# A change to a kernel

A Trainium2 kernel in raw Bass. Each change is traced through the code before it is run; then its result is given, and at the end why.

## The inputs

From the reference program:

~~~python
D_MODEL = 1024
BATCH = 1
SEQ = 256
DEPTH = 2
GRID_W = 64
CTX_LEN = 256
EPS = 1e-6
A_HEADS = 4
A_HEAD_DIM = 128
A_WIDTH = A_HEADS * A_HEAD_DIM
SHORT_CONV_W = 5
DELTA_CHUNK = 64
B_Q_HEADS = 8
B_KV_HEADS = 2
B_HEAD_DIM = 64
B_GROUP = B_Q_HEADS // B_KV_HEADS
B_WIDTH = B_Q_HEADS * B_HEAD_DIM
B_KV_WIDTH = B_KV_HEADS * B_HEAD_DIM
ROPE_AXIS_PAIRS = B_HEAD_DIM // 4
ROPE_THETA = 10000.0
Q_BLOCK = 128
OFF_Z_A = 3 * A_WIDTH
OFF_BA_A = OFF_Z_A + A_WIDTH
OFF_Q_B = OFF_BA_A + 4 * A_HEADS
OFF_K_B = OFF_Q_B + B_WIDTH
OFF_V_B = OFF_K_B + B_KV_WIDTH
HYB_IN_WIDTH = OFF_V_B + B_KV_WIDTH
MIX_WIDTH = A_WIDTH + B_WIDTH
CONF_WIDTH = D_MODEL
CONF_KERNEL = 31
FFN_HIDDEN = ((8 * D_MODEL + 3 * 256 - 1) // (3 * 256)) * 256
N_EVEN = (DEPTH + 1) // 2
N_ODD = DEPTH // 2
F32 = jnp.float32
DEPTH_2 = 4
N_MIXERS = 3
ALPHA = (2.0 * DEPTH_2) ** 0.25
BETA = (8.0 * DEPTH_2) ** -0.25
LN_EPS = 1e-5
HEAD_NORM_EPS = 1e-6
HGRN_EXPAND = 128
HGRN_DK = HGRN_EXPAND
def setup_inputs(seed=0):
    out = dict(first_inputs(seed))
    for name, value in second_inputs(seed + 1).items():
        if name != "x":
            out[name + "_2"] = value
    return out
def setup_inputs(seed=0):
    import zlib
    import numpy as np
    out = dict(_drawn_inputs(seed))
    spreads = {}
    factors = {'g_ffn_post': 2.836,
     'hyb_out_norm': 3.832,
     'hyb_q_norm': 8.0,
     'hyb_k_norm': 8.0,
     'conf_b_in': 8.0,
     'conf_dw_b': 5.493,
     'conf_ln_g': 3.162,
     'conf_ln_b': 8.0,
     'conf_b_out': 5.935,
     'hgrn_norm_w_2': 8.0,
     'hgrn_lb_logits_2': 6.299,
     'mlstm_norm_w_2': 8.0,
     's5_a_re_2': 64.0,
     's5_a_im_2': 63.272,
     's5_log_dt_2': 64.0,
     's5_b_re_2': 64.0,
     's5_b_im_2': 64.0,
     's5_c_re_2': 64.0,
     's5_c_im_2': 64.0}
    for name, (base, spread) in spreads.items():
        noise = np.random.default_rng([zlib.crc32(name.encode()), seed]).standard_normal(out[name].shape)
        drawn = base * np.exp(spread * noise) if base else spread * noise
        out[name] = __import__('jax').numpy.asarray(drawn.astype(out[name].dtype))
    for name, factor in factors.items():
        out[name] = (out[name] * factor).astype(out[name].dtype)
    return out
~~~

## The kernel

This version passes the check below. Parts that the changes do not touch are left out, as marked.

~~~python
from contextlib import ExitStack
import numpy as np
import concourse.bass as bass
from concourse import mybir
F32 = mybir.dt.float32
F32R = mybir.dt.float32r
U32 = mybir.dt.uint32
ALU = mybir.AluOpType
ACT = mybir.ActivationFunctionType
AXX = mybir.AxisListType.X
P = 128
D = 1024
KC = D // P
T = 256
# ... lines 15 to 17 left out
COND = 6 * D // P
SLAB = 2048
SLAB_TILES = SLAB // P
RING = 5
SPLITS = 2
# ... lines 23 to 43 left out
ALPHA = 8.0 ** 0.25
# ... lines 45 to 78 left out
class Signal:
    def __init__(self, sem):
        self.sem, self.count = sem, 0
    def events(self, n):
        first = self.count + 1
        self.count += n
        return [(self.sem, first + i) for i in range(n)]
# ... lines 86 to 90 left out
    def link(self, ins):
        self.count += 1
        ins.then_inc(self.sem, 1)
        self.eng.wait_ge(self.sem, self.count)
# ... lines 95 to 101 left out
        self.ap, self.before, self.full, self.free = ap, before, full, free
class Weights:
    def __init__(self, ring, parts, loaded, used, rounded, split):
        self.ring, self.parts, self.loaded, self.used = ring, parts, loaded, used
        self.rounded, self.split_done = rounded, split
# ... lines 107 to 113 stand in the diff
            self.split_slabs += range(first, first + n)
        self.count += n
        return first
    def next(self, pe):
# ... lines 118 to 120 left out
        if i in self.split_slabs:
            s = self.split_slabs.index(i)
            pe.wait_ge(self.split_done, s + 1)
            return self.parts[:, s % SPLITS, 0, :], self.parts[:, s % SPLITS, 1, :]
        pe.wait_ge(self.loaded[i % RING], 16 * (i // RING + 1))
        return self.ring[:, i % RING, :],
    def free(self, i):
# ... lines 128 to 144 stand in the diff
            s = self.split_to
            i = self.split_slabs[s]
            for half in range(2):
                cols = slice(half * SLAB // 2, (half + 1) * SLAB // 2)
                dve.wait_ge(self.rounded, 2 * s + half + 1)
                ins = dve.tensor_tensor(self.parts[:, s % SPLITS, 1, cols], self.ring[:, i % RING, cols],
                                        self.parts[:, s % SPLITS, 0, cols].bitcast(F32), ALU.subtract)
            ins.then_inc(self.split_done, 1)
            self.split_to += 1
    def matmul(self, pe, *args, **kw):
        mm = pe.matmul(*args, **kw)
        if self.release:
            mm.then_inc(self.used, 1)
            self.release = False
        return mm
    def product(self, pe, out, w, x, start, stop):
# ... lines 161 to 164 left out
class Core:
    def __init__(self, nc, ctx, vec_dram, const_dram):
# ... lines 167 to 175 left out
        self.h = sb("residual", [P, KC, T])
# ... lines 177 to 182 left out
        with nc.sbuf_tensor("work", [P, self.work_n], F32) as work:
            self.work = work
        self.x_parts = sb("input_parts", [P, 2, KC, T], F32R)
# ... lines 186 to 191 left out
        self.loaded = [sem(f"slab_loaded{i}") for i in range(RING)]
        self.used = sem("slab_used")
# ... lines 194 to 200 left out
        self.jobs = 0
        self.counters = {}
        self.sem = sem
        self.weights = Weights(self.ring, weight_parts, self.loaded, self.used, sem("slab_rounded"),
                               sem("slab_split"))
        self.vec_dram, self.const_dram = vec_dram, const_dram
        self.root_free = None
        self.h_ready = None
    def counter(self, name):
        if name not in self.counters:
            self.counters[name] = Signal(self.sem(name))
        return self.counters[name]
    def job(self, free=None):
        b = self.jobs % BANKS
        self.jobs += 1
        job = Job(self.psum[:, b, :], self.last_free[b], self.bank_full[b].event(),
                  free or self.bank_free[b].event())
        self.last_free[b] = job.free
        return job
# ... lines 220 to 222 left out
        job = Job(self.psum[:, b, :], self.last_free[b], None, free)
# ... lines 224 to 227 left out
    def v(self, name, i=0, n=1, rows=P):
        at = VEC_AT[name][0] + i
        return self.vec[0:rows, at:at + n]
# ... lines 231 to 245 left out
def over_chunks(ap, n):
    return ap.unsqueeze(1).broadcast_to([ap.shape[0], n, ap.shape[1]])
# ... lines 248 to 273 left out
        self.k.h_ready = [(self.k.consts_loaded, 64)] * KC
        self.k.parts_ready = None
# ... lines 276 to 302 left out
def add_bias(k, dve, layer, first, n):
    bias = k.v("b_mod", layer * COND + first, n).unsqueeze(2).broadcast_to([P, n, 2])
    return dve.tensor_tensor(k.mods[layer][:, first:first + n, :],
                             mod_columns(k, layer, first, n).rearrange("p (n c) -> p n c", c=2), bias, ALU.add)
def gain(k, dve, layer, i, part, name, cond, add):
# ... lines 308 to 320 left out
        self.jobs = [k.job(e) for e in self.taken]
# ... lines 322 to 335 left out
        for j, job in enumerate(self.jobs):
# ... lines 337 to 345 left out
        for j, job in enumerate(self.jobs):
# ... lines 347 to 359 left out
class BackgroundModulation:
# ... lines 361 to 363 left out
        self.full = core.counter("background_row").events(len(self.work))
# ... lines 365 to 370 left out
        core.background = self
# ... lines 372 to 377 left out
    def fill(self, pe, pieces, last=None):
        k = self.k
        last = len(self.work) if last is None else last
        while pieces and self.at < 2 * last:
            i, half = divmod(self.at, 2)
# ... lines 383 to 396 left out
    def take(self, act, pieces, last=None):
# ... lines 398 to 413 left out
def root_inverse(act, chain, out, sums, eps, free=None):
# ... lines 415 to 420 left out
    return act.activation(out, out, ACT.Exp, scale=-0.5)
# ... lines 422 to 425 left out
def split_normed(k, dve, out, parts, x, gain, shift, hi_ready, ready, out_ready=None):
# ... lines 427 to 437 left out
    def __init__(self, core, x, x_ready, out, gain, shift, split=False, sq_at=AT_SQ):
        self.x, self.x_ready, self.out, self.gain, self.shift = x, x_ready, out, gain, shift
        self.split, self.sq_at = split, sq_at
# ... lines 441 to 443 left out
        self.sq = k.area(self.sq_at, KC, T)
        self.rs = k.area(AT_RS, T)
        self.squared = k.counter("squared").events(KC)
        self.job = k.job()
        self.root = k.counter("root_ready").event()
        self.next_slab = k.weights.count
# ... lines 450 to 490 left out
class OutProjection(Stage):
    def __init__(self, core, x, x_ready, chunks, rms_gain=None, bias=None, ln=None, glu=False, split=False):
        self.x, self.x_ready, self.chunks = x if isinstance(x, tuple) else (x,), x_ready, chunks
        self.split = split
        self.rms_gain, self.bias, self.ln, self.glu = rms_gain, bias, ln, glu
# ... lines 496 to 499 left out
        self.sq = k.area(AT_SQ, KC, T)
        self.rs = k.area(AT_RS, T)
        self.gate = k.area(AT_RS, 2, T)
        self.y_ready = k.counter("y_ready_act" if self.ln is None else "y_ready").events(KC)
# ... lines 504 to 515 left out
        self.root = k.counter("root_ready").event()
        slabs = (2 if self.glu else 1) * self.chunks * KC // SLAB_TILES
        self.slab0 = k.weights.reserve(slabs, len(self.x) == 2)
        self.next_slab = k.weights.count
        self.last_slab = [self.slab0 + (j + 1) * slabs // len(self.out_jobs) - 1 +
                          (1 if (j + 1) * slabs % len(self.out_jobs) else 0) for j in range(len(self.out_jobs))]
        self.h_new = k.counter("residual_ready").events(KC)
# ... lines 523 to 529 left out
        k.h_ready = self.h_new
# ... lines 531 to 549 left out
        for j, job in enumerate(self.out_jobs):
# ... lines 551 to 567 left out
    def scalar(self, act):
# ... lines 569 to 606 left out
        if self.split:
            act.wait_ge(*self.scaled)
            gain, shift = (k.v(n, self.ln * KC, KC) for n in ("ln_g", "ln_b"))
            round_normed(act, self.parts[0], self.y, gain, shift, self.hi_ready)
    def vector(self, dve):
        k = self.k
        if self.ln is None:
# ... lines 614 to 621 left out
            if self.split:
                for c in range(KC):
                    dve.wait_ge(*self.hi_ready[c])
                    dve.tensor_tensor(self.parts[1][:, c, :], k.h[:, c, :], self.parts[0][:, c, :].bitcast(F32),
                                      ALU.subtract).then_inc(self.parts_ready[c][0], 1)
                dve.wait_ge(*self.parts_ready[-1])
            return
        if self.glu:
            for c, job in enumerate(self.out_jobs):
                k.weights.split_through(dve, self.last_slab[c] + 1)
                dve.wait_ge(*self.gated[c])
                dve.tensor_tensor(self.y[:, c, :], job.ap[:, 0:T], self.gate[:, c % 2, :], ALU.mult)\
                   .then_inc(self.gate_used[c][0], 1)
                dve.wait_ge(*self.gate_used[c])
                dve.scalar_tensor_tensor(self.y[:, c, :], k.h[:, c, :], ALPHA, self.y[:, c, :], ALU.mult, ALU.add)\
                   .then_inc(self.y_ready[c][0], 1)
        else:
            for j, job in enumerate(self.out_jobs):
                k.weights.split_through(dve, self.last_slab[j] + 1)
                dve.wait_ge(*job.full)
                for t in range(2):
                    c = 2 * j + t
                    dve.scalar_tensor_tensor(self.y[:, c, :], k.h[:, c, :], ALPHA, job.ap[:, t * T:(t + 1) * T],
                                             ALU.mult, ALU.add).then_inc(self.y_ready[c][0], 1)
        dve.wait_ge(*self.sum_job.full)
        dve.tensor_copy(self.rs, self.sum_job.ap[:, 0:T]).then_inc(self.sum_job.free[0], 1)
        dve.wait_ge(*self.sum_job.free)
        dve.tensor_tensor(self.y, self.y, over_chunks(self.rs, KC), ALU.subtract).then_inc(self.centred[0], 1)
        dve.wait_ge(*self.root)
        gain, shift = (k.v(n, self.ln * KC, KC) for n in ("ln_g", "ln_b"))
        if self.split:
            dve.tensor_tensor(self.y, self.y, over_chunks(self.rs, KC), ALU.mult).then_inc(self.scaled[0], 1)
            dve.wait_ge(*self.scaled)
# ... lines 655 to 657 left out
        for c in range(KC):
            dve.tensor_scalar(k.h[:, c, :], self.y[:, c, :], gain[:, c:c + 1], shift[:, c:c + 1],
                              ALU.mult, ALU.add).then_inc(self.h_new[c][0], 1)
        dve.wait_ge(*self.h_new[-1])
LATE = 4
EXP_LN = "natural_log_exp_and_others"
class NormedProjection(Stage):
    def __init__(self, core, x, x_ready, chunks, ln, glu=False, split=False):
        self.x, self.x_ready, self.chunks = x if isinstance(x, tuple) else (x,), x_ready, chunks
        self.ln, self.glu, self.split = ln, glu, split
        super().__init__(core)
    def setup(self):
        k = self.k
        self.y, self.sq = k.area(AT_Y, KC, T), k.area(AT_SQ, KC, T)
        self.rs, self.mean_sq = k.area(AT_RS, T), k.area(AT_RS + T, T)
        self.gate = k.area(AT_RS, 2, T)
        self.late_sum, self.shift = k.area(AT_HID, T), k.area(AT_HID + T, T)
        self.h_old = k.h_ready
        self.groups = [(c,) for c in range(KC)] if self.glu else [(0, 1), (2, 3), (4, 5), (6,), (7,)]
# ... lines 677 to 684 stand in the diff
            self.gated = k.counter("out_gate").events(KC)
            self.gate_used = k.counter("out_gate_used").events(KC)
        slabs = (2 if self.glu else 1) * self.chunks * KC // SLAB_TILES
        self.slab0 = k.weights.reserve(slabs, len(self.x) == 2)
        self.next_slab = k.weights.count
        per = (2 if self.glu else 1) * self.chunks
        self.last_slab = [self.slab0 + -(-per * (g[-1] + 1) // SLAB_TILES) - 1 for g in self.groups]
        self.out_jobs = []
        for g in self.groups:
            c = g[-1]
# ... lines 695 to 703 stand in the diff
            self.parts_ready = k.counter("normed_ready").events(KC)
            k.parts_ready = self.parts_ready
        k.h_ready = self.h_new
        self.root_free, k.root_free = k.root_free, self.h_new[-1]
    def columns(self, pe, out, n, pause=None):
        k = self.k
        for c in range(self.chunks):
# ... lines 711 to 719 left out
            if n == 0:
                pe.wait_ge(*self.x_ready[c])
# ... lines 722 to 725 left out
    def early_sums(self, pe):
        k = self.k
        begin(pe, self.mean_job)
        pe.wait_ge(*self.sum_ready)
        pe.matmul(self.mean_job.ap[:, 0:T], k.c("mean"), self.late_sum, start=True, stop=False)
        begin(pe, self.var_job)
        pe.wait_ge(*self.sq_ready)
        pe.matmul(self.var_job.ap[:, 0:T], k.c("mean"), self.sq[:, 0, :], start=True, stop=False)
    def tensor(self, pe):
        k = self.k
        for g, job in zip(self.groups, self.out_jobs):
            begin(pe, job)
            for i, c in enumerate(g):
# ... lines 739 to 746 left out
                if c == LATE:
                    begin(pe, self.shift_job)
                    pe.wait_ge(*self.shift_sum)
                    pe.matmul(self.shift_job.ap[:, 0:T], k.c("mean"), self.sq[:, 0, :], start=True, stop=True)                      .then_inc(self.shift_job.full[0], 1)
        pe.wait_ge(*self.y_late[-1])
        pe.matmul(self.mean_job.ap[:, 0:T], k.c("mean"), self.y[:, KC - 1, :], start=False, stop=True)          .then_inc(self.mean_job.full[0], 1)
        pe.wait_ge(*self.squared[-1])
        pe.matmul(self.var_job.ap[:, 0:T], k.c("mean"), self.sq[:, KC - 1, :], start=False, stop=True)          .then_inc(self.var_job.full[0], 1)
    def square(self, act, i, first, n):
        act.wait_ge(*(self.moved if first == 0 else self.y_late[first + n - 1 - LATE]))
# ... lines 757 to 808 stand in the diff
            if g[0] == KC - 2:
                chain.link(dve.tensor_tensor(self.late_sum, y[:, 4, :], y[:, 5, :], add))
                dve.wait_ge(*self.squared[1])
# ... lines 812 to 828 stand in the diff
                    dve.wait_ge(*job.full)
                if c >= LATE:
# ... lines 831 to 837 stand in the diff
                dve.tensor_tensor(sq[:, 0, :], sq[:, 0, :], sq[:, 1, :], add).then_inc(self.shift_sum[0], 1)
            if g[0] == KC - 2:
# ... lines 840 to 882 stand in the diff
        super().__init__(core)
    def setup(self):
        k = self.k
        self.hid = k.area(AT_HID_NEW, 2, T)
        self.parts = k.hid_parts[:, 0], k.hid_parts[:, 1]
        self.slab0 = k.weights.reserve(FC, True)
# ... lines 889 to 892 left out
        self.jobs = [k.job(self.whole[0])]
        self.up_job = k.claim(self.whole[0])
        self.jobs += [k.job(free) for free in self.whole[1:]]
    def tensor(self, pe):
        k = self.k
        for j, job in enumerate(self.jobs):
# ... lines 899 to 904 left out
            if j == 0:
                begin(pe, self.up_job)
                for c in range(KC):
                    pe.wait_ge(*self.x_ready[c])
# ... lines 909 to 916 left out
        for j, job in enumerate(self.jobs):
# ... lines 918 to 922 left out
    def vector(self, dve):
        for j, job in enumerate(self.jobs):
# ... lines 925 to 931 left out
            dve.tensor_tensor(lo, hid, hi.bitcast(F32), ALU.subtract).then_inc(self.ready[j][0], 1)
# ... lines 933 to 937 left out
SPLIT_MIXERS = ("hgrn0", "hgrn1", "mlstm")
# ... lines 939 to 965 left out
class HybridProjection(Stage):
# ... lines 967 to 987 left out
        self.jobs = [k.job(free) for free in self.taken]
# ... lines 989 to 997 left out
        self.squared = k.counter("head_squared").events(len(self.heads))
# ... lines 999 to 1004 left out
        self.rs = [k.area(at, x.shape[1]) for at, (x, _, _) in zip(starts, self.heads)]
        self.batches = [(range(0, 8), k.area(0, starts[8])), (range(8, 13), k.area(starts[8], starts[13] - starts[8]))]
        self.root_exp = k.counter("head_root").events(2)
        self.sq = k.area(starts[-1], 2, T2)
# ... lines 1009 to 1016 left out
        for job, name in zip(self.gate_jobs, ("hyb_beta_w", "hyb_g_w")):
# ... lines 1018 to 1022 left out
        for n, (job, (_, tokens, _)) in enumerate(zip(self.jobs, self.chunks)):
# ... lines 1024 to 1044 left out
    def scalar(self, act):
# ... lines 1046 to 1058 left out
        k.act.link(act.activation(self.g_abs, self.g_abs, ACT.Exp, scale=-1.0))
        act.activation(self.g_abs, self.g_abs, ACT.Ln, bias=k.eps[0:8, 2:3]).then_inc(self.gate_exp[0], 1)
# ... lines 1061 to 1065 left out
        for n, (job, (x, tokens, kind)) in enumerate(zip(self.jobs, self.chunks)):
# ... lines 1067 to 1079 left out
        for i, (x, _, scale) in enumerate(self.heads):
# ... lines 1081 to 1089 left out
            act.activation(self.rs[i], self.sum_jobs[i].ap[:, 0:n], ACT.Ln, bias=k.eps[:, 0:1],
                           scale=scale).then_inc(self.log_ready[i][0], 1)
# ... lines 1092 to 1095 left out
    def vector(self, dve):
        k = self.k
        chain = k.dve
# ... lines 1099 to 1124 left out
        for i, (x, _, _) in enumerate(self.heads):
            n = x.shape[1]
            dve.wait_ge(*self.root_exp[0 if i < 8 else 1])
            gain = (P ** -0.5 if i < 4 else 1.0) if i < 8 else k.v("hyb_q_norm" if i < 12 else "hyb_k_norm")
# ... lines 1129 to 1141 left out
class HybridAttention(Stage):
# ... lines 1143 to 1167 left out
    def tensor(self, pe):
# ... lines 1169 to 1175 left out
        for u in range(len(self.units) + 1):
            if u < len(self.units):
                j, half, t = self.units[u]
# ... lines 1179 to 1201 left out
    def scalar(self, act):
# ... lines 1203 to 1206 left out
        for u in range(len(self.units) + 1):
            if u < len(self.units):
# ... lines 1209 to 1211 left out
                act.activation(self.probs[:, u % 2, :], self.score_jobs[u].ap[:, :], ACT.Exp,
                               bias=k.cols[:, 1, u:u + 1], scale=0.125, accum_out=k.cols[:, 2, u:u + 1])\
# ... lines 1214 to 1225 left out
    def vector(self, dve):
        k = self.k
        for u in range(len(self.units) + 1):
# ... lines 1229 to 1237 left out
            if u >= 2 and u % 2 == 0:
                m = u // 2 - 1
                j, half, _ = self.units[u - 1]
# ... lines 1241 to 1248 left out
        self.job = k.job(self.turned)
# ... lines 1250 to 1286 left out
class Delta(Stage):
# ... lines 1288 to 1312 left out
        self.x_ready = k.counter("inverse_x").events(4 * len(LEVELS))
# ... lines 1314 to 1354 left out
        for i, (job, src) in enumerate(zip(self.tok_jobs, (self.kf, self.kf, self.vf, self.vf))):
# ... lines 1356 to 1457 left out
        for i, job in enumerate(self.tok_jobs):
# ... lines 1459 to 1493 left out
    def vector(self, dve):
        k, s, chain = self.k, self.seq, self.k.dve
# ... lines 1496 to 1551 left out
        for g, (d, t) in enumerate(self.groups):
            last = (P - 1) * (1 - d)
# ... lines 1554 to 1615 left out
        self.squared = k.counter("readout_squared").events(TT)
        self.o = k.area(H_K, TT, A_HEADS, P)
        self.sq = k.area(H_V, TT, A_HEADS, P)
        self.jobs = k.take(TT)
        self.root = k.counter("readout_root").events(TT)
# ... lines 1621 to 1676 left out
DVE_TAPS = CONV_C - PE_TAPS
class ConformerIn(Stage):
    def __init__(self, core, x, x_ready):
        self.x, self.x_ready = x, x_ready
# ... lines 1681 to 1685 left out
        self.gate = k.area(F_G, 2, T)
# ... lines 1687 to 1691 left out
        self.gated = k.counter("conf_gate").events(KC)
        self.ready = k.counter("conf_u").events(KC)
        self.conv_ready = k.counter("convolved").events(KC)
        self.jobs, self.tap_jobs = [], []
# ... lines 1696 to 1725 left out
    def make_taps(self, act, c):
# ... lines 1727 to 1729 left out
        for i in range(PE_TAPS):
            ins = act.activation(self.taps[:, c % 2, i, :], k.c("ident"), ACT.Identity,
                                 scale=k.v("conf_dw_w", (DVE_TAPS + i) * KC + c))
        ins.then_inc(self.taps_ready[c][0], 1)
    def scalar(self, act):
        k = self.k
        self.make_taps(act, 0)
        for j, job in enumerate(self.jobs):
# ... lines 1738 to 1740 left out
            act.activation(self.gate[:, j % 2, :], job.ap[:, T:2 * T], ACT.Sigmoid,
                           bias=k.v("conf_b_in", KC + j)).then_inc(self.gated[j][0], 1)
# ... lines 1743 to 1774 left out
class ConformerNorm(Stage):
    def __init__(self, core, x, x_ready):
        self.x, self.x_ready = x, x_ready
# ... lines 1778 to 1780 left out
        self.sq, self.rs = k.area(AT_SQ, KC, T), k.area(AT_RS, T)
        self.mean_job = k.job()
        self.var_job = k.job()
        self.centred = k.counter("centred").event()
        self.squared = k.counter("squared").events(KC)
        self.root = k.counter("root_ready").event()
        self.scaled = k.counter("norm_scaled").event()
# ... lines 1788 to 1790 left out
        for job, src, ready in ((self.mean_job, self.x, self.x_ready), (self.var_job, self.sq, self.squared)):
# ... lines 1792 to 1796 left out
    def scalar(self, act):
# ... lines 1798 to 1805 left out
        for c in range(KC):
            act.activation(self.x[:, c, :], self.x[:, c, :], ACT.Silu, bias=k.v("conf_ln_b", c),
                           scale=k.v("conf_ln_g", c)).then_inc(self.ready[c][0], 1)
# ... lines 1809 to 1817 left out
def conformer(k):
# ... lines 1819 to 1822 left out
    return [pre, conv, norm, OutProjection(k, conv.conv, norm.ready, KC, rms_gain=k.coef[:, 2, :],
                                           bias=k.v("conf_b_out", 0, KC))]
# ... lines 1825 to 1833 left out
def project_columns(k, pe, x, x_ready, jobs):
    for j, job in enumerate(jobs):
        begin(pe, job)
        slab = [s.rearrange("p (k c) -> p k c", k=KC) for s in k.weights.next(pe)]
        for half in range(2):
            for c in range(KC):
                if j == 0:
                    pe.wait_ge(*x_ready[c])
                mm = k.weights.product(pe, job.ap[:, half * T:(half + 1) * T],
                                       [s[:, c, half * P:(half + 1) * P] for s in slab],
                                       [part[:, c, :] for part in x], c == 0, c == KC - 1)
        mm.then_inc(job.full[0], 1)
def project_tokens(k, pe, x, jobs):
    for job in jobs:
# ... lines 1848 to 1857 left out
class HgrnIn(Stage):
# ... lines 1859 to 1863 left out
        self.x_ready = k.parts_ready
        self.slab0 = k.weights.reserve(16, True)
# ... lines 1866 to 1872 left out
        self.jobs = [k.job(e) for e in self.q_ready + self.f_taken + self.v_ready + self.g_ready]
# ... lines 1874 to 1885 left out
    def tensor(self, pe):
        k = self.k
        x = k.x_parts[:, 0], k.x_parts[:, 1]
        project_columns(k, pe, x, self.x_ready, self.jobs[0:8])
        project_tokens(k, pe, x, self.jobs[8:12])
        project_columns(k, pe, x, self.x_ready, self.jobs[12:16])
    def scalar(self, act):
# ... lines 1893 to 1898 stand in the diff
            act.wait_ge(*self.bound_sums)
            act.activation(self.small[:, 56:72], self.small[:, 56:72], ACT.Ln).then_inc(self.bound_log[0], 1)
        for j in range(4):
            round_to(j + 1)
# ... lines 1903 to 1910 left out
        k.act.link(act.activation(self.kk, self.raw, ACT.Sigmoid, scale=-1.0))
        round_to(9)
        k.act.link(act.activation(self.soft, self.raw, ACT.Abs))
        k.act.link(act.activation(self.soft, self.soft, ACT.Exp, scale=-1.0))
        round_to(10)
        act.activation(self.soft, self.soft, ACT.Ln, bias=k.eps[:, 2:3]).then_inc(self.log1p[0], 1)
        round_to(11)
        if self.layer:
# ... lines 1919 to 1922 left out
            act.activation(self.soft, self.soft, ACT.Ln, bias=k.eps[:, 2:3]).then_inc(self.log_sum[0], 1)
# ... lines 1924 to 1928 left out
        for j in range(4):
            round_to(12 + j + 1)
            act.wait_ge(*self.jobs[12 + j].full)
            act.activation(self.g[:, 2 * j:2 * j + 2, :], pair(self.jobs[12 + j]), ACT.Silu)\
# ... lines 1933 to 1938 stand in the diff
            most, rest = s[:, 72:80], s[:, 80:88]
            chain.link(dve.tensor_tensor(rest, logits[1], logits[2], ALU.max))
            chain.link(dve.tensor_tensor(rest, rest, logits[3], ALU.max))
# ... lines 1942 to 1959 left out
            dve.tensor_tensor(s[:, 112:120], rest, most, ALU.subtract).then_inc(self.bound[0], 1)
            dve.wait_ge(*self.bound)
        def split_to(n):
# ... lines 1963 to 1992 left out
class HgrnAttention(Stage):
# ... lines 1994 to 2016 left out
    def tensor(self, pe):
        k = self.k
        q, kk = self.src.q, self.src.kk
        for l, b in enumerate(H_LEVELS):
# ... lines 2021 to 2030 left out
            for j, job in enumerate(self.jobs[l]):
# ... lines 2032 to 2034 left out
                for i in range(4):
                    h = 4 * (j // 2) + i
                    left, right = (e, e) if b else (kk, q)
# ... lines 2038 to 2079 left out
    def vector(self, dve):
# ... lines 2081 to 2085 left out
        def halves(ap, b):
# ... lines 2087 to 2112 left out
        rs = self.e[:, 0, :].rearrange("p (c t) -> p c t", t=T)
        gain = k.v("hgrn_norm_w", 1 if self.src.layer else 0)
        for j in range(4):
            dve.wait_ge(*self.root[j])
# ... lines 2117 to 2121 left out
    def take(self, dve, l):
# ... lines 2123 to 2126 left out
        for j, job in enumerate(self.jobs[l]):
            dve.wait_ge(*job.full)
            data = job.ap[:, :].rearrange("p (h c) -> p h c", c=P)
# ... lines 2130 to 2153 left out
L_DEN = L_DT + 2 * 3 * P
L_EN = L_DEN + 2 * T
L_SQ = M_K
L_ROWS = M_B
# ... lines 2158 to 2164 stand in the diff
        self.rows = k.area(L_ROWS, 8, T)
        self.gate_taken = k.counter("mlstm_gate_taken").events(2)
        self.gate_jobs = [k.job(e) for e in self.gate_taken]
        self.qk_taken = k.counter("mixer_q").events(4)
# ... lines 2169 to 2174 left out
        self.log1p = k.counter("log1p_ready").event()
        self.rows_ready = k.counter("mlstm_rows").event()
        self.a_taken = k.counter("mlstm_a_columns").event()
# ... lines 2178 to 2192 stand in the diff
        pe.wait_ge(*self.rows_ready)
        for t in range(TT):
            mm = pe.transpose(self.a_job.ap[:, t * 8:t * 8 + 8], self.rows[0:8, 1, t * P:(t + 1) * P],
                              k.c("ident", 0, 8, rows=8))
        mm.then_inc(self.a_job.full[0], 1)
    def scalar(self, act):
# ... lines 2199 to 2210 left out
        act.activation(r[0:8, 3, :], r[0:8, 3, :], ACT.Ln, bias=k.eps[0:8, 2:3]).then_inc(self.log1p[0], 1)
# ... lines 2212 to 2224 left out
        for j in range(4):
            k.weights.round_through(act, self.slab0 + 8 + j + 1)
            act.wait_ge(*self.jobs[8 + j].full)
            act.activation(self.o[:, 2 * j:2 * j + 2, :], pair(self.jobs[8 + j]), ACT.Sigmoid)\
               .then_inc(self.o_ready[j][0], 1)
    def vector(self, dve):
        k, chain, r = self.k, self.k.dve, self.rows
# ... lines 2232 to 2237 stand in the diff
        chain.link(dve.tensor_tensor_scan(r[0:8, 4, :], k.eps[0:8, 2:3].broadcast_to([8, T]), r[0:8, 2, :], 0.0, ALU.mult, ALU.add))
        chain.link(dve.tensor_tensor(r[0:8, 1, :], r[0:8, 0, :], r[0:8, 4, :], ALU.subtract))
        chain.link(dve.tensor_tensor_scan(r[0:8, 5, :], r[0:8, 1, :], r[0:8, 1, :], 0.0, ALU.max, ALU.max))
        dve.scalar_tensor_tensor(r[0:8, 6, :], r[0:8, 4, :], -1.0, r[0:8, 5, :], ALU.mult, ALU.subtract)\
# ... lines 2242 to 2259 left out
class MlstmAttention(Stage):
# ... lines 2261 to 2288 left out
    def tensor(self, pe):
# ... lines 2290 to 2293 left out
        for h in range(HEADS + 1):
# ... lines 2295 to 2307 left out
            if h >= 1:
# ... lines 2309 to 2312 left out
                for i in range(2):
                    for t in range(2):
                        left = k.c("ones") if i else src.v[:, t, w * P:(w + 1) * P]
# ... lines 2316 to 2655 left out
def parts(k, which):
    out = [Start(k)]
    a = k.area(AT_A, KC, T)
    for name, follower in zip(which, list(which[1:]) + [None]):
# ... lines 2660 to 2666 left out
        elif name.startswith("ffn_rms"):
            pre = PreNorm(k, k.h[:, :, :], k.h_ready, k.area(AT_Y, KC, T), k.coef[:, 3, :], k.mod[:, 3 * KC:4 * KC, 0],
                          split=True)
# ... lines 2670 to 2856 left out
~~~

## The check

Each version is built for the chip and then run in the instruction-level simulator with its race detector on. The run must end, and the outputs must be finite and agree with the reference within bounds. A version can fail by a data race, a semaphore race, a deadlock, NaN or inf, wrong values, a read of memory that it has not written, or a refusal by the build. The simulator fills memory that was never written with NaN and refuses most reads of bytes that still belong to an earlier tile. The race detector takes semaphore waits and drains, with what follows from them, as order. Queue order serves between TensorE's matmuls and transposes, except in the row-tile case below; on another engine it does not order a compute instruction's write after an earlier compute instruction's read, whatever the distance. It also counts as data races, when nothing orders them, two engines on one PSUM bank and 32-partition quadrant, reads included; two matmuls from different row tiles of one tiling mode into one bank and quadrant; and two Pool instructions in which different Q7 cores both read or both write the same 16 partitions, the cores being counted from each operand's start partition. A wait on an engine's compute instruction covers its earlier compute instructions. Most reads of SBUF or PSUM bytes last written under another tensor's name are refused, padding included.

## Change 1, to the kernel above

~~~diff
--- before.py
+++ after.py
@@ -107,7 +107,7 @@
         self.at, self.release = 0, False
         self.split_slabs = []
         self.count = 0
-        self.rounded_to = self.split_to = 0
+        self.rounded_to = self.split_to = self.half_at = 0
     def reserve(self, n, split):
         first = self.count
         if split:
@@ -128,17 +128,21 @@
         if i in self.split_slabs:
             return self.split_done, self.split_slabs.index(i) + 1
         return self.used, i + 1
-    def round_through(self, act, last):
+    def round_through(self, act, last, halves=2, left=None):
         while self.rounded_to < len(self.split_slabs) and self.split_slabs[self.rounded_to] <= last:
             s = self.rounded_to
             i = self.split_slabs[s]
-            act.wait_ge(self.loaded[i % RING], 16 * (i // RING + 1))
-            if s >= SPLITS:
-                act.wait_ge(self.used, self.split_slabs[s - SPLITS] + 1)
-            for half in range(2):
+            if self.half_at == 0:
+                act.wait_ge(self.loaded[i % RING], 16 * (i // RING + 1))
+                if s >= SPLITS:
+                    act.wait_ge(*(left or (self.used, self.split_slabs[s - SPLITS] + 1)))
+            for half in range(self.half_at, halves):
                 cols = slice(half * SLAB // 2, (half + 1) * SLAB // 2)
                 act.activation(self.parts[:, s % SPLITS, 0, cols], self.ring[:, i % RING, cols], ACT.Identity)\
                    .then_inc(self.rounded, 1)
+            self.half_at = halves % 2
+            if halves == 1:
+                return
             self.rounded_to += 1
     def split_through(self, dve, last):
         while self.split_to < len(self.split_slabs) and self.split_slabs[self.split_to] <= last:
@@ -677,8 +681,8 @@
         self.y_ready = k.counter("y_ready").events(LATE)
         self.y_late = k.counter("y_late").events(KC - LATE)
         self.squared = k.counter("y_squared").events(4)
-        (self.shift_sum, self.moved, self.sum_ready, self.sq_ready, self.mean_copied,
-         self.var_taken) = k.counter("norm_sums").events(6)
+        (self.shift_sum, self.moved, self.sum_ready, self.sq_ready,
+         self.var_taken) = k.counter("norm_sums").events(5)
         self.shifted, self.mean_squared = k.counter("norm_sums_act").events(2)
         self.root = k.counter("root_ready").event()
         if self.glu:
@@ -695,9 +699,9 @@
             self.out_jobs.append(k.job(self.gate_used[c] if self.glu else (self.y_ready + self.y_late)[c]))
             if LATE in g:
                 self.shift_job = k.job(self.shifted)
-        self.mean_job, self.var_job = k.job(self.mean_copied), k.job(self.var_taken)
         self.scaled = k.counter("y_scaled").events(KC)
-        self.h_new = k.counter("residual_ready").events(2) + k.counter("residual_ready_act").events(KC - 2)
+        self.mean_job, self.var_job = k.job(self.scaled[-1]), k.job(self.var_taken)
+        self.h_new = k.counter("residual_ready_act").events(KC)
         if self.split:
             self.hi_ready = k.counter("input_rounded").events(KC)
             self.parts = k.x_parts[:, 0], k.x_parts[:, 1]
@@ -757,52 +761,73 @@
         act.activation(self.sq[:, first:first + n, :], self.y[:, first:first + n, :], ACT.Square)           .then_inc(self.squared[i][0], 1)
     def scalar(self, act):
         k = self.k
+        early = len(self.x) == 1 and self.split
         for g, job, last in zip(self.groups, self.out_jobs, self.last_slab):
             if g[0] == KC - 1:
                 self.square(act, 2, 6, 1)
             k.weights.round_through(act, last + 1)
+            if g[0] == KC - 1:
+                if early:
+                    k.weights.round_through(act, self.next_slab + 1)
+                if not self.glu:
+                    act.preload_act_table_set(EXP_LN)
             if self.glu:
                 act.wait_ge(*job.full)
                 if g[0] >= 2:
                     act.wait_ge(*self.gate_used[g[0] - 2])
-                act.activation(self.gate[:, g[0] % 2, :], job.ap[:, T:2 * T], ACT.Sigmoid)                   .then_inc(self.gated[g[0]][0], 1)
+                act.activation(self.gate[:, g[0] % 2, :], job.ap[:, T:2 * T], ACT.Sigmoid)\
+                   .then_inc(self.gated[g[0]][0], 1)
             if g[0] == LATE:
                 act.wait_ge(*self.shift_job.full)
-                act.activation(self.shift, self.shift_job.ap[:, 0:T], ACT.Copy, scale=-2.0)                   .then_inc(self.shifted[0], 1)
+                act.activation(self.shift, self.shift_job.ap[:, 0:T], ACT.Copy, scale=-2.0)\
+                   .then_inc(self.shifted[0], 1)
             if g[0] == KC - 2:
                 self.square(act, 0, 0, 4)
                 self.square(act, 1, 4, 2)
-        act.preload_act_table_set(EXP_LN)
-        if len(self.x) == 1 and self.split:
-            k.weights.round_through(act, self.next_slab + 1)
         self.square(act, 3, 7, 1)
-        act.wait_ge(*self.mean_copied)
-        act.activation(self.mean_sq, self.late_sum, ACT.Square).then_inc(self.mean_squared[0], 1)
+        if self.glu:
+            act.preload_act_table_set(EXP_LN)
+        act.wait_ge(*self.mean_job.full)
+        act.activation(self.mean_sq, self.mean_job.ap[:, 0:T], ACT.Square).then_inc(self.mean_squared[0], 1)
+        if not early and self.split:
+            k.weights.round_through(act, self.next_slab + 1, halves=1, left=self.out_jobs[-1].full)
         act.wait_ge(*self.var_taken)
         k.act.link(act.activation(self.rs, self.rs, ACT.Ln, bias=k.eps[:, 1:2]))
         act.activation(self.rs, self.rs, ACT.Exp, scale=-0.5).then_inc(self.root[0], 1)
-        gain, shift = (k.v(n, self.ln * KC, KC) for n in ("ln_g", "ln_b"))
+        shift = k.v("ln_b", self.ln * KC, KC)
+        def residual(c):
+            act.wait_ge(*self.scaled[c])
+            act.activation(k.h[:, c, :], self.y[:, c, :], ACT.Identity, bias=shift[:, c:c + 1])\
+               .then_inc(self.h_new[c][0], 1)
+        if not self.split:
+            for c in range(KC):
+                residual(c)
+            k.weights.round_through(act, self.next_slab)
+            return
         for c in range(KC):
             act.wait_ge(*self.scaled[c])
-            if self.split:
-                act.activation(self.parts[0][:, c, :], self.y[:, c, :], ACT.Identity, scale=gain[:, c:c + 1],
-                               bias=shift[:, c:c + 1]).then_inc(self.hi_ready[c][0], 1)
-            if c >= 2:
-                act.activation(k.h[:, c, :], self.y[:, c, :], ACT.Identity, scale=gain[:, c:c + 1],
-                               bias=shift[:, c:c + 1]).then_inc(self.h_new[c][0], 1)
-        if not self.split:
-            k.weights.round_through(act, self.next_slab)
+            act.activation(self.parts[0][:, c, :], self.y[:, c, :], ACT.Identity, bias=shift[:, c:c + 1])\
+               .then_inc(self.hi_ready[c][0], 1)
+        if not early:
+            k.weights.round_through(act, self.next_slab + 1)
+        for c in range(KC):
+            residual(c)
     def vector(self, dve):
         k, chain = self.k, self.k.dve
         add, mult, subtract = ALU.add, ALU.mult, ALU.subtract
         y, sq = self.y, self.sq
+        early = len(self.x) == 1 and self.split
         for e in self.h_old:
             dve.wait_ge(*e)
         for g, job, last in zip(self.groups, self.out_jobs, self.last_slab):
+            if g[0] == KC - 1:
+                dve.wait_ge(*self.squared[2])
+                dve.tensor_tensor(sq[:, 0, :], sq[:, 0, :], sq[:, 6, :], add).then_inc(self.sq_ready[0], 1)
             k.weights.split_through(dve, last + 1)
             if g[0] == LATE:
                 dve.wait_ge(*self.shifted)
-                dve.tensor_tensor(y[:, 0:4, :], y[:, 0:4, :], over_chunks(self.shift, 4), add)                   .then_inc(self.moved[0], 1)
+                dve.tensor_tensor(y[:, 0:4, :], y[:, 0:4, :], over_chunks(self.shift, 4), add)\
+                   .then_inc(self.moved[0], 1)
                 for c in range(LATE, KC):
                     ins = dve.scalar_tensor_tensor(y[:, c, :], k.h[:, c, :], ALPHA, self.shift, mult, add)
                 chain.link(ins)
@@ -812,17 +837,15 @@
                 chain.link(dve.tensor_tensor(sq[:, 0:2, :], sq[:, 0:2, :], sq[:, 2:4, :], add))
                 chain.link(dve.tensor_tensor(sq[:, 0:2, :], sq[:, 0:2, :], sq[:, 4:6, :], add))
                 chain.link(dve.tensor_tensor(sq[:, 0, :], sq[:, 0, :], sq[:, 1, :], add))
-            if g[0] == KC - 1:
-                dve.wait_ge(*self.squared[2])
-                dve.tensor_tensor(sq[:, 0, :], sq[:, 0, :], sq[:, 6, :], add).then_inc(self.sq_ready[0], 1)
-                if len(self.x) == 1 and self.split:
-                    k.weights.split_through(dve, self.next_slab + 1)
+            if g[0] == KC - 1 and early:
+                k.weights.split_through(dve, self.next_slab + 1)
             for i, c in enumerate(g):
                 data = job.ap[:, i * T:(i + 1) * T]
                 if self.glu:
                     dve.wait_ge(*self.gated[c])
                     product = sq[:, c, :] if c >= LATE else y[:, c, :]
-                    dve.tensor_tensor(product, job.ap[:, 0:T], self.gate[:, c % 2, :], mult)                       .then_inc(self.gate_used[c][0], 1)
+                    dve.tensor_tensor(product, job.ap[:, 0:T], self.gate[:, c % 2, :], mult)\
+                       .then_inc(self.gate_used[c][0], 1)
                     dve.wait_ge(*self.gate_used[c])
                     data = product
                 else:
@@ -831,7 +854,8 @@
                     dve.tensor_tensor(y[:, c, :], y[:, c, :], data, add).then_inc(self.y_late[c - LATE][0], 1)
                     dve.wait_ge(*self.y_late[c - LATE])
                 else:
-                    dve.scalar_tensor_tensor(y[:, c, :], k.h[:, c, :], ALPHA, data, mult, add)                       .then_inc(self.y_ready[c][0], 1)
+                    dve.scalar_tensor_tensor(y[:, c, :], k.h[:, c, :], ALPHA, data, mult, add)\
+                       .then_inc(self.y_ready[c][0], 1)
             if g[-1] == LATE - 1:
                 dve.wait_ge(*self.y_ready[-1])
                 chain.link(dve.tensor_tensor(sq[:, 0:2, :], y[:, 0:2, :], y[:, 2:4, :], add))
@@ -840,43 +864,43 @@
                 dve.tensor_tensor(self.late_sum, self.late_sum, y[:, 6, :], add).then_inc(self.sum_ready[0], 1)
         if self.root_free:
             dve.wait_ge(*self.root_free)
-        dve.wait_ge(*self.mean_job.full)
-        dve.tensor_copy(self.late_sum, self.mean_job.ap[:, 0:T]).then_inc(self.mean_copied[0], 1)
-        dve.wait_ge(*self.mean_copied)
-        def centre(first):
-            return dve.tensor_tensor(y[:, first:first + 2, :], y[:, first:first + 2, :],
-                                     over_chunks(self.late_sum, 2), subtract)
-        centre(0)
-        chain.link(centre(2))
         dve.wait_ge(*self.var_job.full)
         dve.wait_ge(*self.mean_squared)
         dve.tensor_tensor(self.rs, self.var_job.ap[:, 0:T], self.mean_sq, subtract).then_inc(self.var_taken[0], 1)
-        dve.wait_ge(*self.root)
         gain, shift = (k.v(n, self.ln * KC, KC) for n in ("ln_g", "ln_b"))
-        def lower(c):
+        def centre(first):
+            return dve.tensor_tensor(y[:, first:first + 2, :], y[:, first:first + 2, :],
+                                     over_chunks(self.mean_job.ap[:, 0:T], 2), subtract)
+        def scale(first):
+            for c in (first, first + 1):
+                dve.scalar_tensor_tensor(y[:, c, :], y[:, c, :], gain[:, c:c + 1], self.rs, mult, mult)\
+                   .then_inc(self.scaled[c][0], 1)
+        def lower(first):
             if not self.split:
                 return
-            dve.wait_ge(*self.hi_ready[c])
-            dve.wait_ge(*self.h_new[c])
-            dve.tensor_tensor(self.parts[1][:, c, :], k.h[:, c, :], self.parts[0][:, c, :].bitcast(F32), subtract)               .then_inc(self.parts_ready[c][0], 1)
-        for c in range(2):
-            dve.tensor_tensor(y[:, c, :], y[:, c, :], self.rs, mult).then_inc(self.scaled[c][0], 1)
-        for c in range(2):
-            dve.wait_ge(*self.scaled[c])
-            dve.tensor_scalar(k.h[:, c, :], y[:, c, :], gain[:, c:c + 1], shift[:, c:c + 1], mult, add)               .then_inc(self.h_new[c][0], 1)
-        for c in range(2, KC, 2):
-            if c >= LATE:
-                chain.link(centre(c))
-            dve.tensor_tensor(y[:, c, :], y[:, c, :], self.rs, mult).then_inc(self.scaled[c][0], 1)
-            dve.tensor_tensor(y[:, c + 1, :], y[:, c + 1, :], self.rs, mult).then_inc(self.scaled[c + 1][0], 1)
-            lower(c - 2)
-            lower(c - 1)
-        lower(KC - 2)
-        lower(KC - 1)
-        for e in self.h_new:
-            dve.wait_ge(*e)
+            for c in (first, first + 1):
+                dve.wait_ge(*self.hi_ready[c])
+                dve.scalar_tensor_tensor(self.parts[1][:, c, :], y[:, c, :], shift[:, c:c + 1],
+                                         self.parts[0][:, c, :].bitcast(F32), add, subtract)\
+                   .then_inc(self.parts_ready[c][0], 1)
+        centre(0)
+        chain.link(centre(2))
+        dve.wait_ge(*self.root)
+        scale(0)
+        scale(2)
+        lower(0)
+        chain.link(centre(4))
+        scale(4)
+        lower(2)
+        chain.link(centre(6))
+        scale(6)
+        lower(4)
+        lower(6)
         if self.split:
             dve.wait_ge(*self.parts_ready[-1])
+            k.weights.split_through(dve, self.next_slab + 1)
+        for e in self.scaled:
+            dve.wait_ge(*e)
 class GateUp(Stage):
     def __init__(self, core, x, x_ready):
         self.x, self.x_ready = x, x_ready
@@ -1893,6 +1917,7 @@
         k = self.k
         def round_to(n):
             k.weights.round_through(act, self.slab0 + n)
+        round_to(1)
         if self.layer:
             act.wait_ge(*self.bound_shift)
             act.activation(self.small[:, 0:56], self.small[:, 0:56], ACT.Exp).then_inc(self.bound_exp[0], 1)
@@ -1933,6 +1958,7 @@
                .then_inc(self.g_ready[j][0], 1)
     def vector(self, dve):
         k, chain = self.k, self.k.dve
+        k.weights.split_through(dve, self.slab0 + 1)
         s = self.small
         logits = [k.v("lb_logits", i * KC, KC) for i in range(4)]
         if self.layer:
@@ -2158,7 +2184,7 @@
 class MlstmIn(Stage):
     def setup(self):
         k = self.k
-        self.x_ready = k.parts_ready
+        self.x_ready, self.h_ready = k.parts_ready, k.h_ready
         self.slab0 = k.weights.reserve(12, True)
         self.qk, self.v, self.o = k.area(M_Q, KC, T), k.area(M_V, TT, D), k.area(M_G, KC, T)
         self.pad = k.area(L_PAD, KC, T + CONV_M - 1)
@@ -2178,15 +2204,16 @@
         self.a_job = k.job(self.a_taken)
     def tensor(self, pe):
         k = self.k
+        x = k.x_parts[:, 0], k.x_parts[:, 1]
+        project_columns(k, pe, x, self.x_ready, self.jobs[0:1])
         for job, name in zip(self.gate_jobs, ("mlstm_i_w", "mlstm_f_w")):
             begin(pe, job)
             w = k.v(name, 0, KC * 8).rearrange("p (k c) -> p k c", k=KC)
             for c in range(KC):
-                pe.wait_ge(*self.x_ready[c])
+                pe.wait_ge(*self.h_ready[c])
                 mm = pe.matmul(job.ap[0:8, 0:T], w[:, c, :], k.h[:, c, :], start=(c == 0), stop=(c == KC - 1))
             mm.then_inc(job.full[0], 1)
-        x = k.x_parts[:, 0], k.x_parts[:, 1]
-        project_columns(k, pe, x, self.x_ready, self.jobs[0:4])
+        project_columns(k, pe, x, self.x_ready, self.jobs[1:4])
         project_tokens(k, pe, x, self.jobs[4:8])
         project_columns(k, pe, x, self.x_ready, self.jobs[8:12])
         begin(pe, self.a_job)
@@ -2232,6 +2259,7 @@
         for e in self.x_ready:
             dve.wait_ge(*e)
         dve.memset(self.pad[:, :, 0:3], 0.0).then_inc(self.edge[0], 1)
+        k.weights.split_through(dve, self.slab0 + 1)
         dve.wait_ge(*self.log1p)
         chain.link(dve.tensor_scalar(r[0:8, 2, :], r[0:8, 2, :], 0.0, None, ALU.min))
         chain.link(dve.tensor_tensor(r[0:8, 2, :], r[0:8, 2, :], r[0:8, 3, :], ALU.subtract))
~~~

### Trace

1. Hunks in order.
 - `Weights.__init__` gains `half_at`.
 - `round_through` gains `halves` and `left`, and can stop after the first half of a slab. It touches `parts`, `ring`, `rounded`.
 - `setup` drops `mean_copied`. `mean_job` is now freed by `scaled[-1]`, and `h_new` is eight `residual_ready_act` events.
 - `scalar`: rounding and table preload move, ACT squares the mean straight out of PSUM, and all residual chunks are written by ACT after the hi parts.
 - `vector`: `sq_ready` is earlier, the mean is read from PSUM, scaling folds in `gain`, `lower` reads `y`, and the tail waits are on `scaled`.
 - `HgrnIn`: `round_to(1)` and a split come first.
 - `MlstmIn`: `jobs[0:1]` runs before the gate matmuls, which wait for `h_ready`; a split is added after the memset.

2. Does the half round skip or repeat a half? Take a two-part `x` with `split`, and n = `next_slab`. At the last group `last` = n-1, so `round_through(act, last + 1)` already rounds slab n, waiting `used` >= (n-2)+1 as before. The later call with `halves=1` finds slab n+1: `half_at` is 0, range(0,1) runs, `rounded` becomes 2s+1, `half_at` = 1, and it returns with `rounded_to` unmoved. The next call runs range(1,2), `rounded` becomes 2s+2, `half_at` = 2 % 2 = 0, and `rounded_to` advances. Calls with the default 2 leave `half_at` 0. The counts match `dve.wait_ge(self.rounded, 2 * s + half + 1)`.

3. Is the parts slot of slab n+1 free when written? With SPLITS 2 it last held slab n-1. `left` is `out_jobs[-1].full`, put on the last product of the stage. The Trainium skill says matmuls start and complete in program order, so every PE read of slab n-1 is covered. The second half and the DVE split inherit that order. Waiting for `used` at n could need a later PE event, and `left` does not, so no cycle forms here.

4. Can the early rounding hang? It now precedes the gate of chunk 7. Slab n+1 reuses the ring slot of slab n-4, so PE must be past n-4. With glu and 8 chunks a group is 16 tiles, one slab, so n-4 is group 4, while group 7 is slab n-1. PE's way past group 4 does not need the ACT gate of group 7. Without glu, 4 slabs serve the stage and n-4 is its first. No cycle.

5. Semaphore order: `norm_sums` is `shift_sum`, `moved`, `sum_ready`, `sq_ready`, `var_taken`. DVE issues them at chunk 3, at group 4, after group 6, at the start of group 7, and at the variance. Order kept. `squared[2]` comes from `square(act, 2, 6, 1)`, waiting `y_late[2]`, set by DVE at chunk 6, so the early `sq_ready` has its producer. ACT issues `shifted`, then `mean_squared`. `h_new` is issued 0 to 7 by ACT alone, and `scaled` 0 to 7 by DVE.

6. Do ACT and DVE meet in the mean bank? ACT's `Square` reads `mean_job.ap` and increments `mean_squared`; DVE waits for that before the variance subtract and hence before `centre(0)`. The reads do not overlap. The next owner of the bank waits `scaled[-1]`, issued after `chain.link(centre(6))`, and DVE's wait also carries ACT's read. PE is past the bank at `mean_job.full`. The bank rule closes.

7. `mean_sq` is at AT_RS+T, which is also `gate[:, 1]`. ACT used to write it after `mean_copied`, hence after `root_free`. Now it waits `mean_job.full`, which follows `y_late[-1]`, after `gate_used[7]` in the glu case. That DVE instruction also covers all earlier DVE reads, and DVE waited for every `h_old` at the start. `rs` itself is still written by DVE after `root_free`. `late_sum` loses its copy, and no line shown still reads a mean from it.

8. The normalisation by values: centre 0 and 2, link, root, scale 0 and 2. `chain.link(centre(2))` covers `centre(0)`, and centres 4 and 6 are linked before their scales. `scaled` is (y-mean)*gain*rs, and ACT adds `shift` alone for both `parts[0]` and `h`. `lower` computes (y + shift) - hi, the same low part as h - hi. It waits `hi_ready`, which follows ACT's wait on `scaled`, so its own read of `y` is ordered. Operands are legal: the centre has one PSUM input, and `scale` and `lower` use [P,1] scalars from partition 0. `lower` writes `parts[1]`, one of `x_parts`, declared F32R.

9. ACT/DVE cycle? DVE: scale 0, 2, lower 0, centre 4, scale 4, lower 2, centre 6, scale 6, lower 4, 6. ACT takes hi 0 to 7 by `scaled[c]`. `lower(0)` needs hi 0 and 1, which need only scaled 0 and 1; `lower(4)` needs chunks up to 5, already scaled. Then DVE splits slab n+1, whose second half ACT issues after hi 7. All progress.

10. `MlstmIn`: would PE block ACT? Slab n is split by DVE at the last group and n+1 before that stage ends. `jobs[0]` needs slab n and `parts_ready`. The gate matmuls then wait `h_ready`, the ACT residual events, which need no PE progress. `self.h_ready` is taken in setup from `k.h_ready`. `next` still hands out slabs in order, as the gates use none, and the second `project_columns` merely repeats satisfied waits. Moving `jobs[0]` ahead uses its own bank, whose previous owner is an earlier job. DVE's `split_through(dve, self.slab0 + 1)` before `log1p` needs rounding already issued. Closed.

11. `HgrnIn`: `round_to(1)` is what `round_to(j + 1)` did at j = 0. If slab0+1 must wait `used`, PE can start slab0 once DVE, now splitting first, finishes slab0. The stage's PE begins with `project_columns`, so no gate intervenes.

12. What did the removed DVE wait on all `h_new` cover? ACT's residuals now read `y` after the hi parts, while DVE may leave with only `scaled` and `parts_ready`. A following DVE write into AT_Y with no ACT wait would race. Candidates are `dve.memset(self.pad[:, :, 0:3], 0.0)` at L_PAD in `MlstmIn` and the first writes to `small` in `HgrnIn` with layer 1. The bytes depend on L_PAD, AT_Y and the place of `small`, all in lines left out. The printed lines show no overlap; this stays open. Readers of `h` shown are covered: the gates wait `h_ready`, and the next normed stage waits `h_old`.

13. Table preload: without glu it precedes only Identity, Square, Ln and Exp. With glu it follows the last Sigmoid. The Trainium skill says cheap functions are filler in every set.

14. Weighing: counts, slots, banks and cycles close on printed lines. The riskiest new access is DVE's centre reading the mean bank after ACT's square, closed by `dve.wait_ge(*self.mean_squared)`. The residual doubt is the late ACT read of `y` against the next stage's first DVE writes, a data race if the unseen offsets overlap. The forecast is a pass.

Verdict before the run: it passes the check (chance of passing: 68 in 100).

### Result

The version passed the check. It also gave the right result on a Trainium2 chip.

## Why change 1 passed

A near version failed with a data race:

~~~text
RaceCondition: Single-core race (core 0)
WRITE(residual) without proper synchronization with prior op READ(residual) which is PE instruction #7911, but this WRITE is only synchronized with PE instructions through #7910.
Prior Instruction I-9985 :  PE Matmult wait:S[normed_ready]>=57 out=[dt.float32@psum_set+3072:[[4096, 8], [1, 256]]] in=[dt.float32@residual_set:[[2048, 128], [1, 256]], dt.float32@vectors_set+741:[[1101, 128], [1, 8]]] start_tensor_calc=True stop_tensor_calc=False tile_size=(128, 32) tile_position=(0, 0) 
[cut]
~~~

From that version to this one:

~~~diff
--- before.py
+++ after.py
@@ -2185,5 +2185,5 @@
     def setup(self):
         k = self.k
-        self.x_ready = k.parts_ready
+        self.x_ready, self.h_ready = k.parts_ready, k.h_ready
         self.slab0 = k.weights.reserve(12, True)
         self.qk, self.v, self.o = k.area(M_Q, KC, T), k.area(M_V, TT, D), k.area(M_G, KC, T)
@@ -2205,13 +2205,14 @@
     def tensor(self, pe):
         k = self.k
+        x = k.x_parts[:, 0], k.x_parts[:, 1]
+        project_columns(k, pe, x, self.x_ready, self.jobs[0:1])
         for job, name in zip(self.gate_jobs, ("mlstm_i_w", "mlstm_f_w")):
             begin(pe, job)
             w = k.v(name, 0, KC * 8).rearrange("p (k c) -> p k c", k=KC)
             for c in range(KC):
-                pe.wait_ge(*self.x_ready[c])
+                pe.wait_ge(*self.h_ready[c])
                 mm = pe.matmul(job.ap[0:8, 0:T], w[:, c, :], k.h[:, c, :], start=(c == 0), stop=(c == KC - 1))
             mm.then_inc(job.full[0], 1)
-        x = k.x_parts[:, 0], k.x_parts[:, 1]
-        project_columns(k, pe, x, self.x_ready, self.jobs[0:4])
+        project_columns(k, pe, x, self.x_ready, self.jobs[1:4])
         project_tokens(k, pe, x, self.jobs[4:8])
         project_columns(k, pe, x, self.x_ready, self.jobs[8:12])
@@ -2259,4 +2260,5 @@
             dve.wait_ge(*e)
         dve.memset(self.pad[:, :, 0:3], 0.0).then_inc(self.edge[0], 1)
+        k.weights.split_through(dve, self.slab0 + 1)
         dve.wait_ge(*self.log1p)
         chain.link(dve.tensor_scalar(r[0:8, 2, :], r[0:8, 2, :], 0.0, None, ALU.min))
~~~

The easiest break is in `MlstmIn`, whose gate matmuls read `k.h` rather than `x_parts`. Before the change, `lower` waited for `self.h_new[c]` before it raised `parts_ready`, so that event also meant that the residual chunk was written. Now `lower` forms the low part from `y` and `shift` and waits only for `hi_ready`. ACT writes `k.h` later, after all eight hi parts and, where `early` is false, a rounding call. `parts_ready` therefore says nothing about `k.h`.

The near version kept `pe.wait_ge(*self.x_ready[c])` with `self.x_ready = k.parts_ready`. Its message shows a PE matmul waiting for `normed_ready` >= 57, reading `residual_set` and eight weight columns, with start true and stop false: a gate matmul at c = 0. The unordered WRITE(residual) is not named by engine. The repair points to the ACT `residual(c)` write: its wait on `h_ready` puts the read after that write and would not order a later one. Without that wait the gate can read the old chunk.

The version that passed saves `k.h_ready`, which is `h_new` on `residual_ready_act`, and uses `pe.wait_ge(*self.h_ready[c])`. This orders each gate read after its ACT write. Running `jobs[0:1]` first needs no such wait, because it reads the parts and the weight slabs and not `k.h`. The rule comes from the check and the message: a write and a read on two engines need a semaphore order. The near version on a chip is not run.

The trace in hindsight. The forecast was right. Step 10 names the deciding wait on `h_ready`, and step 12 says "the gates wait `h_ready`". Neither says that `parts_ready` stopped implying a written `k.h`, and step 14 ranks the mean bank as the riskiest access instead. 

Step 4's "4 slabs serve the stage" holds for 8 chunks (8 * 8 / 16 = 4); the argument passed as `chunks` is left out. Step 3 rests on the left-out lines that raise `out_jobs[-1].full`. Step 12 left open a clash of late ACT reads of `y` with the next stage's first DVE writes; the simulator run reports no such race in this schedule. The message concerns `k.h` and does not bear on that doubt.

To carry over. When a change moves a buffer's writer behind the event that consumers wait for, list every reader of that buffer and check that its wait is on the new writer's event or on one that also means that the write is done, as the gate reads of `k.h` needed here.
